# A change to a kernel

A Trainium2 kernel in raw Bass. Each change is traced through the code before it is run; then its result is given, and at the end why.

## The inputs

From the reference program:

~~~python
D_MODEL = 1024
BATCH = 1
SEQ = 256
DEPTH = 1
HEAD_DIM = 64
NSA_HEADS = 8
NSA_KV_GROUPS = 2
NSA_HPG = NSA_HEADS // NSA_KV_GROUPS
NSA_WIDTH = NSA_HEADS * HEAD_DIM
NSA_KV_COLS = NSA_KV_GROUPS * HEAD_DIM
FOX_HEADS = 8
FOX_WIDTH = FOX_HEADS * HEAD_DIM
CMP_BLOCK = 32
CMP_STRIDE = 16
CMP_HIDDEN = 256
SEL_BLOCK = 64
SEL_TOPN = 16
SEL_Q_BLOCK = 32
WINDOW = 512
Q_BLOCK = 128
N_EXPERTS = 32
TOP_K = 4
D_FF = D_MODEL
SWIGLU_LIMIT = 7.0
SWIGLU_ALPHA = 1.702
RMS_EPS = 1e-6
NEG_INF = -1e30
FORCED_SCORE = 1e9
S1 = NSA_WIDTH
S2 = S1 + 6 * NSA_KV_COLS
S3 = S2 + 3 * NSA_HEADS
S4 = S3 + 3 * FOX_WIDTH
S5 = S4 + FOX_HEADS
D_IN = S5 + 2 * D_MODEL
kernel_name = 'hybrid_nsa_fox_moe_block'
~~~

The reference program's inputs, by name, type and shape:

~~~text
x: float32 [1, 256, 1024]
g_attn: float32 [1, 1024]
w_in: float32 [1, 1024, 4896]
qn_nsa: float32 [1, 64]
kn_cmp: float32 [1, 64]
kn_sel: float32 [1, 64]
kn_win: float32 [1, 64]
pos_cmp_k: float32 [1, 32, 64]
w_ck1: float32 [1, 2048, 256]
b_ck1: float32 [1, 256]
w_ck2: float32 [1, 256, 64]
b_ck2: float32 [1, 64]
pos_cmp_v: float32 [1, 32, 64]
w_cv1: float32 [1, 2048, 256]
b_cv1: float32 [1, 256]
w_cv2: float32 [1, 256, 64]
b_cv2: float32 [1, 64]
b_nsa_gate: float32 [1, 24]
qn_fox: float32 [1, 64]
kn_fox: float32 [1, 64]
b_forget: float32 [1, 8]
w_up_nsa: float32 [1, 512, 1024]
w_up_fox: float32 [1, 512, 1024]
b_merge: float32 [1, 2048]
w_out: float32 [1, 1024, 1024]
g_mlp: float32 [1, 1024]
w_router: float32 [1, 1024, 32]
b_router: float32 [1, 32]
w_e_gate: float32 [1, 32, 1024, 1024]
b_e_gate: float32 [1, 32, 1024]
w_e_up: float32 [1, 32, 1024, 1024]
b_e_up: float32 [1, 32, 1024]
w_e_down: float32 [1, 32, 1024, 1024]
b_e_down: float32 [1, 32, 1024]
~~~

## The kernel

This version passes the check below. Parts that the changes do not touch are left out, as marked.

~~~python
import itertools
from contextlib import ExitStack
import concourse.bass as bass
from concourse import mybir
ALU = mybir.AluOpType
ACT = mybir.ActivationFunctionType
F32 = mybir.dt.float32
F32R = mybir.dt.float32r
I32 = mybir.dt.int32
AX = mybir.AxisListType
P = 128
T = 256
NT = T // P
D = 1024
KD = D // P
DH = 64
DE = DH + 1
HN = 8
G = 2
HF = 8
NC = 16
# ... lines 22 to 30 left out
RING = (3, 4, 5)
EX_ORDER = (7, 3, 6, 4, 5, 0, 1, 2)
EX_SLOTS = len(EX_ORDER)
IN_HEADS = EX_SLOTS
STEPS = 4
SLOPES = [2.0 ** (-8.0 * (h + 1) / HN) for h in range(HN)]
C_Q, C_KV = 0, 512
C_KW, C_GATE = 1024, 1280
C_FQ, C_FK, C_FV, C_FL, C_MERGE = 1304, 1816, 2328, 2840, 2848
R_GA, R_GM, R_PK, R_PV, R_BK1, R_BV1, R_BM = 0, 8, 16, 32, 48, 50, 52
R_QN, R_KC, R_KS, R_KW, R_QF, R_KF, R_ALL = 68, 69, 70, 71, 72, 73, 74
B_GATE, B_CK2, B_CV2, B_ROUTER, B_ALL = 0, 32, 96, 160, 192
def build(nc, a, out):
    with ExitStack() as ctx:
        def sb(name, shape, dt=F32):
            return ctx.enter_context(nc.sbuf_tensor(name, shape, dt))
        def sem(name):
            return ctx.enter_context(nc.semaphore(name))
        banks = [ctx.enter_context(nc.psum_tensor(f"bank{i}", [P, 512], F32)) for i in range(4)]
        bank45 = ctx.enter_context(nc.psum_tensor("bank45", [P, 2, 512], F32))
        bank67 = ctx.enter_context(nc.psum_tensor("bank67", [P, 2, 512], F32))
        PJ = [banks[0], banks[1]]
        S = [banks[2], banks[3]]
        TB = [bank45[:, 0, :], bank45[:, 1, :]]
        OB = [bank67[:, 0, :], bank67[:, 1, :]]
# ... lines 56 to 58 left out
        PROJ = [bank67[:, 0, :], bank67[:, 1, :], banks[2], banks[3]] + [banks[0], banks[1]] * 4
        LIFT = [banks[0], banks[1], banks[2], banks[3], bank67[:, 0, :], bank67[:, 1, :], banks[0], banks[1]]
        FIRST_BANKS = [banks[2], banks[0], bank67[:, 0, :], bank45[:, 0, :]]
        LOGITS = [banks[0], banks[2]]
        LAST_TURN = [TB[0], banks[2]]
        with ExitStack() as parts:
# ... lines 65 to 70 stand in the diff
            oT_hi = parts.enter_context(nc.sbuf_tensor("oT_hi", [P, 4, 2, T], F32R))
        xn = sb("xn", [P, NT, D])
# ... lines 73 to 75 left out
        with ExitStack() as parts:
            parts.enter_context(nc.sbuf_tensor("expert_rows", [P, 1536], F32))
            bias_parts = parts.enter_context(nc.sbuf_tensor("bias_parts", [P, 2, 512], F32R))
        OT_PLACE = (0, 3, 1, 2)
        heads = sb("heads", [P, 7200])
        hT = heads[:, 4096:6144].rearrange("p (k t) -> p k t", t=T)
        e_bias = heads[:, 2048:3072].rearrange("p (m n) -> p m n", m=2)
        late = ring[:, 6, :]
        work = sb("work", [P, 2304])
        vrow = rows[0:R_ALL, 3712:3712 + P]
# ... lines 86 to 89 left out
        ident = sb("ident", [P, P])
        causal = sb("causal", [P, T])
        upto = sb("upto", [P, P])
        before = upto
        ones = sb("ones", [P, P])
# ... lines 95 to 111 left out
        q_tok = rows[:, o:o + NT * HN * DH].rearrange("p (t i u d) -> p t i u d", t=NT, u=G, d=DH); o += NT * HN * DH
# ... lines 113 to 118 left out
        vs = xflat[:, 0:256].rearrange("p (t g d) -> p t g d", t=NT, g=G)
        vw = xflat[:, 256:512].rearrange("p (t g d) -> p t g d", t=NT, g=G)
        fv = xflat[:, 512:1536].rearrange("p (t h d) -> p t h d", t=NT, h=HF)
        kc_dup = xflat[:, 1536:2048].rearrange("p (t g u d) -> p t g u d", t=NT, g=G, u=2)
        vc_dup = late[:, 2048:2560].rearrange("p (t g u d) -> p t g u d", t=NT, g=G, u=2)
# ... lines 124 to 142 left out
        sq = [work[:, 512 * i:512 * i + 512] for i in range(2)]
# ... lines 144 to 148 left out
        def sm_(n, shape=None, **kw):
            v = small[:, cur[0]:cur[0] + n]
            cur[0] += n
            assert cur[0] <= 760
            return v.rearrange(shape, **kw) if shape else v
        ss = sm_(2); rr = sm_(2); minus_half = sm_(8)
        ssq = sm_(8); rrq = sm_(8)
        gates = sm_(64, "p (t n) -> p t n", t=NT)
# ... lines 157 to 162 left out
        lg = sm_(64, "p (t e) -> p t e", t=NT); top8 = sm_(16, "p (t e) -> p t e", t=NT)
        above = sm_(64, "p (t e) -> p t e", t=NT)
        tot = sm_(8)
# ... lines 166 to 171 stand in the diff
        ck64 = late[0:NC, 3456:3456 + G * DH]
        ck_sq = late[0:NC, 3600:3728]
# ... lines 174 to 176 left out
        brow = late[0:1, 1856:1856 + B_ALL]
# ... lines 178 to 189 left out
        combT = work[0:E, 1152:1408].rearrange("p (t q) -> p t q", t=NT)
        logits = work[:, 1472:1536].rearrange("p (t e) -> p t e", t=NT)
# ... lines 192 to 198 stand in the diff
        second_in, quarter_done = [sem(f"second_half_in{i}") for i in range(3)], sem("first_quarter_done")
        vrow_set, pool_step, consts_made = map(sem, ("vrow_set", "pool_step", "consts_made"))
        mean_made, inv_made = sem("mean_made"), sem("inv_made")
# ... lines 202 to 208 stand in the diff
        proj_done, proj_read_a, proj_read_v = sem("proj_done"), sem("proj_read_a"), sem("proj_read_v")
        gates_kept, gates_tanh, f_abs, f_exp, f_ln, f_neg = map(sem, (
            "gates_kept", "gates_tanh", "f_abs", "f_exp", "f_ln", "f_neg"))
        f_summed, f_placed = sem("f_summed"), sem("f_placed")
        kv_turned, blk_made, hid_done, hid_in, hid_tanh, hid_made, hid_rows, hid_turned = map(sem, (
            "kv_turned", "blk_made", "hid_done", "hid_in", "hid_tanh", "hid_made", "hid_rows", "hid_turned"))
        ck_done, ck_kept, ck_turned, ck_ready = map(sem, ("ck_done", "ck_kept", "ck_turned", "ck_ready"))
        turned, kept_a, kept_v = sem("turned"), sem("kept_a"), sem("kept_v")
        cs_done, cs_max, cs_exp, cp_made, cp_turned, cpT_made = map(sem, (
            "cs_done", "cs_max", "cs_exp", "cp_made", "cp_turned", "cpT_made"))
        s_done, s_max, p_made, p_scaled, p_turned, pT_made, o_done = map(sem, (
            "s_done", "s_max", "p_made", "p_scaled", "p_turned", "pT_made", "o_done"))
        merge_done, merge_made = sem("merge_done"), sem("merge_made")
        oT_hi_made, oT_lo_made, up_done, y_made, yT_hi_made, yT_lo_made, out_used, out_done = map(sem, (
# ... lines 223 to 244 left out
        WIDE = [([q_tok[:, t, i] for t in range(NT)], qT[:, i, :], scaled[:, 16 + i:17 + i]) for i in range(4)] \
            + [([k[:, t] for t in range(NT)], kT, gain_of(row)) for k, kT, row in ((ks_tok, ksT, R_KS), (kw_tok, kwT, R_KW))]
        N_WIDE = len(WIDE)
        UNITS = [(fk_tok, fkT, 2 * i, gain_of(R_KF)) for i in range(4)] \
# ... lines 249 to 252 left out
        INVERTED = [rr[:, 0:1], rr[:, 1:2]] + [rrq[:, 0:G]] * 4 + [rrq] * 5 + [ck_r[0:NC, :], rrq] \
            + [rr[:, 0:1], rr[:, 1:2]]
        N_INV = len(INVERTED)
        CHAIN = 2
        block = ctx.enter_context(nc.Block())
        w_in = a["w_in"][0].rearrange("(k p) n -> p k n", p=P)
# ... lines 259 to 277 left out
        slot_of = {name: RING[i % len(RING)] for i, name in enumerate(in_ring)}
        slot_of["cv1"] = IN_HEADS
        view, arrives, n_in = {}, {}, [0] * (EX_SLOTS + 1)
# ... lines 281 to 293 left out
        def low_of(j):
            if j in LOW_BY_VECTOR:
                return (lo_made_v, LOW_BY_VECTOR.index(j) + 1)
            return (lo_made, LOW_BY_GPSIMD.index(j) + 1)
# ... lines 298 to 332 left out
        def wait_block(eng, name):
            s, v = arrives[name]
            eng.wait_ge(ring_in[s], v)
# ... lines 336 to 347 left out
        ex_src = {"gate": "w_e_gate", "up": "w_e_up", "down": "w_e_down"}
        def col(ap, n):
# ... lines 350 to 365 stand in the diff
            for r0, nr, name in ((R_GM, 8, "g_mlp"), (R_BK1, 2, "b_ck1"), (R_BV1, 2, "b_cv1"), (R_BM, 16, "b_merge")):
                sp.dma_start(vrow[r0:r0 + nr, :], a[name][0].rearrange("(r n) -> r n", r=nr)).then_inc(vec_in, 16)
            for r0, name in ((R_QN, "qn_nsa"), (R_KC, "kn_cmp"), (R_KS, "kn_sel"), (R_KW, "kn_win"),
                             (R_QF, "qn_fox"), (R_KF, "kn_fox")):
                n = G if r0 in (R_QN, R_KC, R_KS, R_KW) else 1
                sp.dma_start(vrow[r0:r0 + 1, 0:n * DH].rearrange("r (u d) -> r u d", u=n),
                             a[name].unsqueeze(1).to_broadcast([1, n, DH])).then_inc(vec_in, 16)
            for r0, name in ((R_PK, "pos_cmp_k"), (R_PV, "pos_cmp_v")):
                sp.dma_start(vrow[r0:r0 + 16, :], a[name][0].rearrange("(r u) d -> r (u d)", u=2)).then_inc(vec_in, 16)
            load("kw", BLOCKS[1][1])
            load("q", BLOCKS[2][1])
            def load_late():
                sp.dma_start(w_c2[:, 0, :, :], a["w_ck2"][0].rearrange("(c p) n -> p c n", p=P)).then_inc(w_c2_in, 16)
                sp.dma_start(w_c2[:, 1, :, :], a["w_cv2"][0].rearrange("(c p) n -> p c n", p=P)).then_inc(w_c2_in, 16)
                sp.dma_start(w_r[:, :, :], a["w_router"][0].rearrange("(k p) n -> p k n", p=P)).then_inc(w_r_in, 16)
# ... lines 381 to 392 left out
            def load_quarters(h):
                s = EX_ORDER[ex_place("down", h, STEPS - 1) % EX_SLOTS]
                for i in range(2):
                    part = slice(2048 * i, 2048 * i + 2048)
                    sp.dma_start(ring[:, s, part], source("down", h, E - 1)[:, part]).then_inc((ring_in[s], last_in[h])[i], 16)
# ... lines 398 to 404 left out
            def load_as_used(m, h, e, place):
# ... lines 406 to 409 left out
                load_part(m, h, e, place, 0)
                sp.wait_ge(*user)
# ... lines 412 to 417 stand in the diff
                    sp.wait_ge(vrow_set, 1)
                    for user in ex_freed[ex_place(m, h, 0, True)]:
# ... lines 420 to 498 left out
            for c in range(2):
                for t in range(NT):
# ... lines 501 to 505 left out
                    dst = out[0, P * t:P * t + P, :].rearrange("p (h c n) -> p h c n", h=2, c=2)
# ... lines 507 to 509 left out
        def _(pool):
# ... lines 511 to 543 left out
            def invert():
                r = INVERTED[turn[0]]
# ... lines 546 to 553 stand in the diff
                                    compare_op=ALU.not_equal, fill=1.0, base=0,
                                    pattern=[[0, HN], [-1, NC]], channel_multiplier=1)
# ... lines 556 to 560 left out
            nc.gpsimd.memset(blk[0], 0.0)
            nc.gpsimd.memset(blk[1], 0.0)
# ... lines 563 to 569 stand in the diff
            for t in range(NT):
                invert()
            pool.wait_ge(last_added, 1)
            for i, (c, t, h) in enumerate(POOL_ADDS):
                o = 512 * h + 256 * c
                pool.wait_ge(spread_copied, i + 1)
                nc.gpsimd.tensor_tensor(x[:, t, o:o + 256], x[:, t, o:o + 256], by_pool[i], ALU.add).then_inc(pool_added, 1)
        @block.scalar
        def _(act):
            n = [0]
            def step(ins):
                n[0] += 1
                ins.then_inc(a_step, 1)
# ... lines 583 to 591 stand in the diff
                    wait_block(act, name)
                for w, (k, n) in parts:
                    last = nc.scalar.activation(w_hi[:, k, n], w, ACT.Copy)
                last.then_inc(hi_made, 1)
# ... lines 596 to 616 stand in the diff
                act.wait_ge(turned, n + 1)
                if n < N_WIDE:
                    _, dst, gain = WIDE[n]
                    ins = nc.scalar.activation(dst, TB[0][:, 0:T], ACT.Copy, scale=gain)
                else:
                    _, dst, h0, gain = UNITS[n - N_WIDE]
                    ins = nc.scalar.activation(dst[:, h0:h0 + 2, :], TB[0][0:DE, :].rearrange("p (h t) -> p h t", h=2), ACT.Copy,
                                               scale=gain[0:DE, :])
                ins.then_inc(kept_a, 1)
            def next_high(b):
                for k in range(KD):
                    if k < KD - 1:
                        act.wait_ge(chunk_used, (KD - 1) * b + k + 1)
                    else:
# ... lines 631 to 638 stand in the diff
                    act.wait_ge(cs_max, 1)
                    nc.scalar.activation(cp, cp, ACT.Exp).then_inc(cs_exp, 1)
                act.wait_ge(proj_done, i + 1)
                if i == 11:
                    keep_high(MERGE)
                    keep_unit_a(8)
                dve_before = i if i < 10 else 10
# ... lines 646 to 662 stand in the diff
                        nc.scalar.activation(fa[:, :, :], gates[:, :, 24:32], ACT.Abs).then_inc(f_abs, 1)
                        act.wait_ge(f_abs, 1)
                        nc.scalar.activation(fb[:, :, :], fa[:, :, :], ACT.Exp, scale=-1.0).then_inc(f_exp, 1)
# ... lines 666 to 679 stand in the diff
                                     bias=scaled[:, c:c + 1]).then_inc(merge_made, 1)
            keep_high(MERGE + 1)
# ... lines 682 to 690 left out
            def keep_high_o(mix):
                act.wait_ge(o_done, mix + 1)
                for j in range(2):
                    nc.scalar.activation(oT_hi[:, OT_PLACE[2 * mix + j]], OB[j].rearrange("p (k t) -> p k t", k=2),
                                         ACT.Copy).then_inc(oT_hi_made, 1)
# ... lines 696 to 760 left out
            for c in range(2):
                act.wait_ge(last_down, c + 1)
                nc.scalar.activation(e_y[:, 256 * c:256 * c + 256], LAST_DOWN[c][:, 256 * c:256 * c + 256], ACT.Copy).then_inc(y_kept, 1)
            for i, (c, t, h) in enumerate(POOL_ADDS):
                act.wait_ge(last_spread, 2 * NT * c + 2 * t + h + 1)
                nc.scalar.activation(by_pool[i], LAST_BANKS[c][t][h][:, 256 * c:256 * c + 256], ACT.Copy).then_inc(spread_copied, 1)
        @block.vector
        def _(dve):
# ... lines 769 to 772 left out
                dve.wait_ge(v_step, n[0])
            n_inv = [0]
# ... lines 775 to 793 stand in the diff
            keep_hT_tile(R_GA, [PJ[0], PJ[1], S[0], S[1]], 0, 0)
            def keep_low_tile(t, js=(0, 1)):
                q = slice(P * t, P * t + P)
                for j in js:
# ... lines 798 to 815 stand in the diff
            def head_mean(i, n_heads):
                dve.wait_ge(proj_read_a, i + 1)
                step(nc.vector.tensor_reduce(ssq[:, 0:n_heads], sq[i % 2][:, 0:n_heads * DH].rearrange("p (h d) -> p h d", d=DH),
                                             AX.X, ALU.add))
                nc.vector.tensor_scalar(rrq[:, 0:n_heads], ssq[:, 0:n_heads], 1.0 / DH, EPS, ALU.mult, ALU.add).then_inc(mean_made, 1)
# ... lines 821 to 836 stand in the diff
                dve.wait_ge(kv_turned, v + 1)
                tb = TB[v].rearrange("p (g t) -> p g t", g=G)
                for par in range(2):
                    lo = 64 * par
                    for half in range(2):
# ... lines 842 to 845 left out
                        dst = blk[v][lo:lo + 64, 8 * half:8 * half + 8, :, 0:NC - 1].rearrange("p m g i -> p g i m")
# ... lines 847 to 852 left out
            dve.wait_ge(gates_kept, 2)
# ... lines 854 to 858 left out
            nc.vector.tensor_tensor(fb[:, :, :], fa[:, :, :], gates[:, :, 24:32], ALU.subtract).then_inc(f_neg, 1)
            for h in range(HN):
                i, q = h % 4, slice(DH * (h // 4), DH * (h // 4) + DH)
                nc.vector.tensor_scalar(scaled[q, 16 + i:17 + i], vcol[q, R_QN:R_QN + 1], SCALE / SLOPES[h], None, ALU.mult)
# ... lines 863 to 870 stand in the diff
            scale_q(0)
            keep_low_chunks(3, (2, 3, 4, 5))
            head_mean(5, HN)
            keep_low_chunks(3, (6, 7))
# ... lines 875 to 880 stand in the diff
            keep_low_chunks(4, (2, 3))
            dve.wait_ge(hid_turned, 1)
# ... lines 883 to 893 left out
            def keep_unit(n):
                dve.wait_ge(turned, n + 1)
                if n < N_WIDE:
                    _, dst, gain = WIDE[n]
                    ins = nc.vector.tensor_scalar(dst, TB[1][:, 0:T], gain, None, ALU.mult)
                else:
                    _, dst, h0, gain = UNITS[n - N_WIDE]
# ... lines 901 to 907 left out
            nc.vector.scalar_tensor_tensor(out=hflat, in0=hid_b, scalar=1.0, in1=hid_a, op0=ALU.add, op1=ALU.mult).then_inc(hid_made, 1)
            head_scale(7, 0, HF, fk_tok[:, 1, :, 0:DH])
            dve.wait_ge(f_summed, 1)
            nc.vector.tensor_tensor(before[:, :], upto[:, :], ident[:, :], ALU.subtract).then_inc(order_made, 1)
            nc.vector.tensor_copy(b_router, OB[0][:, 32:64])
# ... lines 913 to 918 stand in the diff
            dve.wait_ge(ck_done, 1)
            step(nc.vector.tensor_copy(ck_sq, S[1][0:NC, 0:P]))
            step(nc.vector.tensor_tensor(ck_sq, ck_sq, ck_sq, ALU.mult))
            step(nc.vector.tensor_reduce(ck_ss[0:NC, :], ck_sq.rearrange("p (g d) -> p g d", g=G), AX.X, ALU.add))
            nc.vector.tensor_scalar(ck_r[0:NC, :], ck_ss[0:NC, :], 1.0 / DH, EPS, ALU.mult, ALU.add).then_inc(mean_made, 1)
# ... lines 924 to 926 left out
            dve.wait_ge(inv_made, n_inv[0] - 1)
            nc.vector.tensor_tensor(ck64.rearrange("p (g d) -> p g d", g=G), S[1][0:NC, 0:P].rearrange("p (g d) -> p g d", g=G),
                                    col(ck_r[0:NC, :], DH), ALU.mult)
            nc.vector.tensor_copy(vc16, S[1][0:NC, P:2 * P]).then_inc(ck_kept, 1)
# ... lines 931 to 934 left out
            for g in range(G):
                last = nc.vector.tensor_tensor(
                    v_block[:, :, g, :],
# ... lines 938 to 943 stand in the diff
            for t in range(NT):
                for u in range(G):
                    last = nc.vector.tensor_tensor(c4[:, t, 4 * u:4 * u + 4], S[u][:, 64 * t:64 * t + 64].rearrange("p (i c) -> p i c", c=NC),
# ... lines 947 to 952 left out
            nc.vector.tensor_tensor(c3, c3, col(csum, NC), ALU.subtract).then_inc(cs_max, 1)
# ... lines 954 to 969 left out
            def row_max(i, u):
                m = 2 * i + u
                mask, scale = causal, (-SLOPES[(i % 4) + 4 * u] if i < 8 else -1.0)
# ... lines 973 to 1191 left out
            def keep_x(i, u):
                if u % 2 == 0:
                    dst, c = ex_tail, 4
                else:
                    dst, c = ex_lead[((u + 1) // 2) % 2], 0
# ... lines 1197 to 1226 left out
            for c in range(2):
                for t in range(NT):
                    for h in range(2):
# ... lines 1230 to 1233 left out
                        nc.vector.tensor_tensor(x[:, t, o:o + 256], x[:, t, o:o + 256], LAST_BANKS[c][t][h][:, 256 * c:256 * c + 256],
                                                ALU.add).then_inc(last_added, 1)
        @block.tensor
        def _(pe):
            mm = nc.tensor.matmul
            def turn_rows(src, t, bank_list):
                for j in range(2):
                    for k in range(4):
                        c = P * (4 * j + k)
                        last = nc.tensor.transpose(bank_list[2 * t + j][:, P * k:P * k + P], src[:, t, c:c + P], ident[:, :])
                    last.then_inc(xn_turned, 1)
            pe.wait_ge(consts_made, 1)
            for _ in range(10):
                mm(OB[0][:, 0:P], ident[:, :], ident[:, :], start=True, stop=True)
# ... lines 1248 to 1255 stand in the diff
            def project(i, name, n, between={}):
                ps, t = PROJ[i], i % 2
                if i >= 4:
                    before_it = i - 3 if i < 6 else i - 1
                    pe.wait_ge(proj_read_a, before_it)
                    pe.wait_ge(proj_read_v, min(before_it, 10))
                b, q = i // 2, slice(P * t, P * t + P)
# ... lines 1263 to 1286 stand in the diff
            def turn_heads(n):
                if n >= 2:
# ... lines 1289 to 1292 left out
                else:
                    src, dst, h0, gain = UNITS[n - N_WIDE]
                    for h in range(2):
                        for t in range(NT):
                            last = nc.tensor.transpose(TB[n % 2][0:DE, 256 * h + P * t:256 * h + P * t + P],
# ... lines 1298 to 1315 stand in the diff
                        last.then_inc(chunk_used, 1)
# ... lines 1317 to 1323 stand in the diff
            for v in range(2):
                for g in range(G):
                    for t in range(NT):
                        last = nc.tensor.transpose(TB[v][:, 256 * g + P * t:256 * g + P * t + P],
                                                   (kc_dup, vc_dup)[v][:, t, g].rearrange("p u d -> p (u d)"), ident[:, :])
                last.then_inc(kv_turned, 1)
# ... lines 1330 to 1335 stand in the diff
            wait_block(pe, "ck1")
            wait_block(pe, "cv1")
# ... lines 1338 to 1346 left out
            nc.tensor.transpose(S[0][:, P:2 * P], hid_a, ident[:, :]).then_inc(hid_turned, 1)
# ... lines 1348 to 1361 left out
            for v in range(2):
                for g in range(G):
                    c0 = P * v + DH * g
# ... lines 1365 to 1376 left out
            def compressed_scores():
# ... lines 1378 to 1380 left out
                for t in range(NT):
                    for i in range(4):
                        for u in range(G):
                            c0 = 64 * t + NC * i
                            last = mm(S[u][:, c0:c0 + NC], qT[rows_of(u), i, P * t:P * t + P], kcT[rows_of(u), :], start=True, stop=True)
                last.then_inc(cs_done, 1)
            def turn_keys():
                pe.wait_ge(proj_read_v, 8)
# ... lines 1389 to 1392 left out
            pe.wait_ge(proj_read_v, 10)
            turn_heads(8)
            turn_heads(9)
            def merge(c, ks=range(KD)):
                if ks.start == 0:
                    if c >= 2:
# ... lines 1399 to 1404 stand in the diff
                    mm(PJ[c % 2][:, 0:T], w_hi[:, k, w], hT_hi[:, k, :], start=(k == 0), stop=False)
                    mm(PJ[c % 2][:, 0:T], w_hi[:, k, w], hT_lo[:, k, :], start=False, stop=False)
                    last = mm(PJ[c % 2][:, 0:T], w_lo[:, k, w], hT_hi[:, k, :], start=False, stop=(k == KD - 1))
# ... lines 1408 to 1468 left out
            def lift(c, mix):
# ... lines 1470 to 1480 left out
                ps = LIFT[c][:, T * mix:T * mix + T]
# ... lines 1482 to 1508 left out
            def out_piece(kk, t, halves=(0, 1)):
                q, w = slice(P * t, P * t + P), quarter(OUT + kk)
                for h in halves:
                    ps = (S, TB)[t][h][:, :].rearrange("p (a b) -> p a b", b=P)
# ... lines 1513 to 1782 left out
~~~

## The check

Each version is built for the chip and then run in the instruction-level simulator with its race detector on. The run must end, and the outputs must be finite and agree with the reference within bounds. A version can fail by a data race, a semaphore race, a deadlock, NaN or inf, wrong values, a read of memory that it has not written, or a refusal by the build. The simulator fills memory that was never written with NaN and refuses most reads of bytes that still belong to an earlier tile.

## Change 1, to the kernel above

~~~diff
--- before.py
+++ after.py
@@ -65,6 +65,8 @@
             w_hi, w_lo = (parts.enter_context(nc.sbuf_tensor(n, [P, KD, 512], F32R)) for n in ("w_hi", "w_lo"))
             hT_hi, hT_lo = (parts.enter_context(nc.sbuf_tensor(n, [P, KD, T], F32R)) for n in ("hT_hi", "hT_lo"))
         ring = sb("ring", [P, EX_SLOTS, 4096])
+        with ExitStack() as parts:
+            xT_hi, xT_lo = (parts.enter_context(nc.sbuf_tensor(n, [P, KD, T], F32R)) for n in ("xT_hi", "xT_lo"))
         spare = sb("spare", [P, 2, 4096])
         x = sb("x", [P, NT, D])
         with ExitStack() as parts:
@@ -166,6 +168,8 @@
         b_router = sm_(E)
         now = sm_(16)
         slopes = sm_(HN)
+        b_gate = sm_(32)
+        diag_r = work[:, 2048:2304].rearrange("p (t q) -> p t q", t=NT)
         assert cur[0] <= 760
         hid = late[:, 3072:3200].rearrange("p (v c n) -> p v c n", v=2, c=2)
         hid_a, hid_b = late[:, 3200:3328], late[:, 3328:3456]
@@ -192,7 +196,10 @@
         x_in = [sem(f"x_in{t}") for t in range(NT)]
         vec_in, small_in, ebias_in, bdown_in, out_sent = map(sem, (
             "vec_in", "small_in", "ebias_in", "bdown_in", "out_sent"))
-        gain_rows_in, kv_lead_in, w_c2_in, w_r_in = map(sem, ("gain_rows_in", "kv_lead_in", "w_c2_in", "w_r_in"))
+        gain_rows_in, w_c2_in, w_r_in = map(sem, ("gain_rows_in", "w_c2_in", "w_r_in"))
+        kv_in = [sem(f"kv_piece_in{i}") for i in range(4)]
+        diag_made, r_spread, h_scaled, hn_hi_made, hn_lo_made = map(sem, (
+            "diag_made", "r_spread", "h_scaled", "hn_hi_made", "hn_lo_made"))
         gain_turned, gain_kept = sem("gain_turned"), sem("gain_kept")
         ring_in = [sem(f"ring_in{i}") for i in range(EX_SLOTS)] + [sem("in_heads")]
         spare_in = [sem(f"spare_in{i}") for i in range(2)]
@@ -202,7 +209,7 @@
         order_made = sem("order_made")
         v_step, a_step, v_loop_step = sem("vector_step"), sem("scalar_step"), sem("vector_loop_step")
         vec_turned, vec_kept = sem("vec_turned"), sem("vec_kept")
-        xn_made, xn_turned, hT_made = sem("xn_made"), sem("xn_turned"), sem("hT_made")
+        xn_turned, hT_made = sem("xn_turned"), sem("hT_made")
         hT_hi_made, hT_lo_made = sem("hT_hi_made"), sem("hT_lo_made")
         hi_made, chunk_used = sem("hi_made"), sem("chunk_used")
         lo_made, lo_made_v = sem("low_made_by_gpsimd"), sem("low_made_by_vector")
@@ -350,16 +357,22 @@
             return ap.unsqueeze(2).to_broadcast([ap.shape[0], ap.shape[1], n])
         @block.sync
         def _(sp):
-            for t in range(NT):
+            def load_x(t):
                 sp.dma_start(x[:, t, :], a["x"][0, P * t:P * t + P, :]).then_inc(x_in[t], 16)
+            def load_kv(k0, k1, arrived):
+                sp.dma_start(view["kv"][:, k0:k1, :], w_in[:, k0:k1, C_KV:C_KV + 512]).then_inc(arrived, 16)
+            load_x(0)
+            load_kv(0, 1, kv_in[0])
+            load_kv(1, 2, kv_in[1])
+            load_x(1)
+            load_kv(2, 4, kv_in[2])
+            load_kv(4, 6, kv_in[3])
+            load_kv(6, 8, ring_in[slot_of["kv"]])
             def load(name, pieces):
                 for u, (src, c0, w) in enumerate(pieces):
                     part = slice(DH * u, DH * u + DH) if name == "up_nsa" else slice(0, P)
                     sp.dma_start(view[name][part, :, c0:c0 + w], src).then_inc(ring_in[slot_of[name]], 16)
             sp.wait_ge(vrow_set, 1)
-            sp.dma_start(vrow[R_GA:R_GA + 8, :], a["g_attn"][0].rearrange("(r n) -> r n", r=8)).then_inc(gain_rows_in, 16)
-            sp.dma_start(view["kv"][:, 0:4, :], w_in[:, 0:4, C_KV:C_KV + 512]).then_inc(kv_lead_in, 16)
-            sp.dma_start(view["kv"][:, 4:8, :], w_in[:, 4:8, C_KV:C_KV + 512]).then_inc(ring_in[slot_of["kv"]], 16)
             for c0, w, name in ((B_GATE, 24, "b_nsa_gate"), (B_GATE + 24, 8, "b_forget"), (B_CK2, DH, "b_ck2"),
                                 (B_CV2, DH, "b_cv2"), (B_ROUTER, E, "b_router")):
                 sp.dma_start(brow[:, c0:c0 + w], a[name]).then_inc(small_in, 16)
@@ -412,6 +425,8 @@
                 sp.dma_start(ring[:, EX_ORDER[n], 2048:4096], source(m, h, e)[:, 2048:4096]).then_inc(second_in[n], 16)
             def load_spares():
                 for h in range(2):
+                    if h == 0:
+                        sp.wait_ge(proj_done, 12)
                     sp.dma_start(spare[:, h, :], source("gate", h, E - STEPS)).then_inc(spare_in[h], 16)
             def expert_head(first, end):
                 for m, h in HEAD[first:end]:
@@ -546,8 +561,6 @@
                 turn[0] += 1
                 pool.wait_ge(mean_made, turn[0])
                 nc.gpsimd.tensor_tensor(r, r, minus_half[0:r.shape[0], 0:r.shape[1]], ALU.pow).then_inc(inv_made, 1)
-            for t in range(NT):
-                invert()
             step(nc.gpsimd.memset(spread[:, :], 0.0))
             nc.gpsimd.affine_select(out=spread[:, :].rearrange("p (h c) -> p h c", h=HN),
                                     in_=spread[:, :].rearrange("p (h c) -> p h c", h=HN),
@@ -563,7 +576,7 @@
             for h in range(HN):
                 nc.gpsimd.memset(slopes[:, h:h + 1], SLOPES[h])
             nc.gpsimd.memset(fq_tok[:, :, :, DH:DE], 1.0 / SCALE).then_inc(consts_made, 1)
-            for _ in range(N_INV - 2 * NT):
+            for _ in range(N_INV - NT):
                 invert()
             for j in LOW_BY_GPSIMD:
                 keep_low(pool, nc.gpsimd, j, lo_made)
@@ -583,9 +596,8 @@
                 act.wait_ge(a_step, n[0])
             def square_rows(t, squares):
                 nc.scalar.activation(squares, x[:, t, :], ACT.Square, accum_out=ss[:, t:t + 1]).then_inc(squared, 1)
-            for t in range(NT):
-                act.wait_ge(x_in[t], 16)
-                square_rows(t, heads[:, 2048 + D * t:2048 + D * t + D])
+            act.wait_ge(vrow_set, 1)
+            act.dma_start(vrow[R_GA:R_GA + 8, :], a["g_attn"][0].rearrange("(r n) -> r n", r=8)).then_inc(gain_rows_in, 16)
             def keep_high(j):
                 parts, names = split_piece(j)
                 for name in names:
@@ -596,21 +608,28 @@
             def keep_high_tile(t, j):
                 act.wait_ge(hT_made, 2 * t + j + 1)
                 k, q = slice(4 * j, 4 * j + 4), slice(P * t, P * t + P)
-                nc.scalar.activation(hT_hi[:, k, q], hT[:, k, q], ACT.Copy).then_inc(hT_hi_made, 1)
+                nc.scalar.activation(xT_hi[:, k, q], hT[:, k, q], ACT.Copy).then_inc(hT_hi_made, 1)
             def keep_high_lead(k):
-                act.wait_ge(kv_lead_in, 16)
+                act.wait_ge(kv_in[(0, 1, 2, 2, 3, 3)[k]], 16)
                 nc.scalar.activation(w_hi[:, k, :], view["kv"][:, k, :], ACT.Copy).then_inc(hi_made, 1)
             keep_high_tile(0, 0)
             keep_high_lead(0)
             keep_high_tile(0, 1)
-            for k in (1, 2, 3):
+            keep_high_lead(1)
+            keep_high_tile(1, 0)
+            keep_high_lead(2)
+            keep_high_tile(1, 1)
+            for k in (3, 4, 5):
                 keep_high_lead(k)
-            for k in (4, 5):
+            for k in (6, 7):
                 keep_high(k)
-            keep_high_tile(1, 0)
-            keep_high(6)
-            keep_high_tile(1, 1)
-            keep_high(7)
+            for t in range(NT):
+                act.wait_ge(x_in[t], 16)
+                square_rows(t, heads[:, 2048 + D * t:2048 + D * t + D])
+            def keep_high_normed(i):
+                act.wait_ge(h_scaled, i + 1)
+                ks = slice(2 * i, 2 * i + 2)
+                nc.scalar.activation(hT_hi[:, ks, :], hT[:, ks, :], ACT.Copy).then_inc(hn_hi_made, 1)
             def two(ap):
                 return ap.unsqueeze(2).to_broadcast([P, G, 2, DH])
             def keep_unit_a(n):
@@ -631,8 +650,13 @@
                         act.wait_ge(proj_done, 2 * b + 2)
                     keep_high(KD * (b + 1) + k)
             next_high(0)
+            act.wait_ge(inv_made, NT)
+            for t in range(NT):
+                last = nc.scalar.activation(diag_r[:, t, :], ident[:, :], ACT.Copy, scale=rr[:, t:t + 1])
+            last.then_inc(diag_made, 1)
             for i in range(12):
                 b, t, ps = i // 2, i % 2, PROJ[i]
+                r = rr[:, t:t + 1]
                 if t == 1 and 0 < b < 5:
                     next_high(b)
                 if i == 11:
@@ -646,17 +670,14 @@
                 if i >= 2 and b < 5:
                     act.wait_ge(proj_read_v, dve_before - 1)
                 if b == 0:
-                    if t == 0:
-                        act.wait_ge(xn_turned, 4)
                     kv = ps[:, :].rearrange("p (j g d) -> p j g d", j=4, g=G)
-                    nc.scalar.activation(kc_dup[:, t], two(kv[:, 0]), ACT.Copy)
-                    nc.scalar.activation(vc_dup[:, t], two(kv[:, 1]), ACT.Copy)
-                    nc.scalar.activation(vs[:, t], kv[:, 3], ACT.Copy)
-                    nc.scalar.activation(sq[i % 2][:, 0:P], ps[:, 256:384], ACT.Square).then_inc(proj_read_a, 1)
+                    nc.scalar.activation(kc_dup[:, t], two(kv[:, 0]), ACT.Copy, scale=r)
+                    nc.scalar.activation(vc_dup[:, t], two(kv[:, 1]), ACT.Copy, scale=r)
+                    nc.scalar.activation(vs[:, t], kv[:, 3], ACT.Copy, scale=r)
+                    nc.scalar.activation(sq[i % 2][:, 0:P], ps[:, 256:384], ACT.Square, scale=r).then_inc(proj_read_a, 1)
                 elif b == 1:
-                    nc.scalar.activation(vw[:, t], ps[:, 128:256].rearrange("p (g d) -> p g d", g=G), ACT.Copy)
-                    nc.scalar.activation(gates[:, t], ps[:, 256:288], ACT.Copy).then_inc(gates_kept, 1)
-                    nc.scalar.activation(sq[i % 2][:, 0:P], ps[:, 0:128], ACT.Square).then_inc(proj_read_a, 1)
+                    nc.scalar.activation(vw[:, t], ps[:, 128:256].rearrange("p (g d) -> p g d", g=G), ACT.Copy, scale=r)
+                    nc.scalar.activation(sq[i % 2][:, 0:P], ps[:, 0:128], ACT.Square, scale=r).then_inc(proj_read_a, 1)
                     if t == 1:
                         act.wait_ge(gates_kept, 2)
                         nc.scalar.activation(gate[:, :, :], gates[:, :, 0:24], ACT.Tanh, scale=0.5).then_inc(gates_tanh, 1)
@@ -666,14 +687,19 @@
                         act.wait_ge(f_exp, 1)
                         nc.scalar.activation(fa[:, :, :], fb[:, :, :], ACT.Ln, bias=1.0).then_inc(f_ln, 1)
                 elif b == 5:
-                    nc.scalar.activation(fv[:, t], ps[:, :].rearrange("p (h d) -> p h d", h=HF), ACT.Copy).then_inc(proj_read_a, 1)
+                    nc.scalar.activation(fv[:, t], ps[:, :].rearrange("p (h d) -> p h d", h=HF), ACT.Copy, scale=r).then_inc(proj_read_a, 1)
                 else:
-                    nc.scalar.activation(sq[i % 2], ps[:, :], ACT.Square).then_inc(proj_read_a, 1)
+                    nc.scalar.activation(sq[i % 2], ps[:, :], ACT.Square, scale=r).then_inc(proj_read_a, 1)
                 if i == 7:
                     act.wait_ge(hid_in, 1)
                     nc.scalar.activation(hid_b, hid_b, ACT.Tanh, scale=0.7978845608028654).then_inc(hid_tanh, 1)
                 if 7 <= i < 11:
+                    if i == 10:
+                        act.wait_ge(hn_lo_made, 4)
                     keep_unit_a(2 * (i - 7))
+                if i == 9:
+                    for j in range(4):
+                        keep_high_normed(j)
             def keep_merge(c):
                 act.wait_ge(merge_done, c + 1)
                 nc.scalar.activation(mergeT[:, c, :], PJ[c % 2][:, 0:T], ACT.Tanh, scale=0.5,
@@ -775,19 +801,12 @@
             def row_mean(t):
                 dve.wait_ge(squared, t + 1)
                 nc.vector.tensor_scalar(rr[:, t:t + 1], ss[:, t:t + 1], 1.0 / D, EPS, ALU.mult, ALU.add).then_inc(mean_made, 1)
-            def norm_row_tile(t):
-                n_inv[0] += 1
-                dve.wait_ge(inv_made, n_inv[0])
-                nc.vector.tensor_scalar(xn[:, t, :], x[:, t, :], rr[:, t:t + 1], None, ALU.mult).then_inc(xn_made, 1)
             def keep_hT_tile(gain_col, bank_list, base, t, js=(0, 1)):
                 for j in js:
                     dve.wait_ge(xn_turned, base + 2 * t + j + 1)
                     nc.vector.tensor_tensor(hT[:, 4 * j:4 * j + 4, P * t:P * t + P],
                                             bank_list[2 * t + j][:, :].rearrange("p (k q) -> p k q", k=4),
                                             col(vcol[:, gain_col + 4 * j:gain_col + 4 * j + 4], P), ALU.mult).then_inc(hT_made, 1)
-            row_mean(0)
-            norm_row_tile(0)
-            row_mean(1)
             dve.wait_ge(gain_turned, 1)
             nc.vector.tensor_copy(vcol[:, R_GA:R_GA + KD], TB[0][:, 0:KD]).then_inc(gain_kept, 1)
             dve.wait_ge(gain_kept, 1)
@@ -798,18 +817,30 @@
                     ks = slice(4 * j, 4 * j + 4)
                     dve.wait_ge(hT_made, 2 * t + j + 1)
                     dve.wait_ge(hT_hi_made, 2 * t + j + 1)
-                    nc.vector.tensor_tensor(hT_lo[:, ks, q], hT[:, ks, q], hT_hi[:, ks, q], ALU.subtract).then_inc(hT_lo_made, 1)
+                    nc.vector.tensor_tensor(xT_lo[:, ks, q], hT[:, ks, q], xT_hi[:, ks, q], ALU.subtract).then_inc(hT_lo_made, 1)
             def keep_low_chunks(b, chunks=range(KD)):
                 for k in chunks:
                     keep_low(dve, nc.vector, KD * b + k, lo_made_v)
-            keep_low_tile(0, (0,))
-            norm_row_tile(1)
-            keep_low_tile(0, (1,))
+            keep_low_tile(0)
+            keep_low_chunks(0, (0, 1))
             keep_hT_tile(R_GA, [PJ[0], PJ[1], S[0], S[1]], 0, 1)
             keep_low_tile(1)
-            keep_low_chunks(0)
+            keep_low_chunks(0, (2, 3, 4, 5, 6, 7))
+            for t in range(NT):
+                row_mean(t)
+                n_inv[0] += 1
             keep_low_chunks(1)
+            def scale_hT(i):
+                dve.wait_ge(r_spread, 1)
+                ks = slice(2 * i, 2 * i + 2)
+                nc.vector.tensor_tensor(hT[:, ks, :], hT[:, ks, :], OB[1][:, 0:T].unsqueeze(1).to_broadcast([P, 2, T]),
+                                        ALU.mult).then_inc(h_scaled, 1)
+            def keep_low_normed(i):
+                dve.wait_ge(hn_hi_made, i + 1)
+                ks = slice(2 * i, 2 * i + 2)
+                nc.vector.tensor_tensor(hT_lo[:, ks, :], hT[:, ks, :], hT_hi[:, ks, :], ALU.subtract).then_inc(hn_lo_made, 1)
             dve.wait_ge(vec_turned, 1)
+            nc.vector.tensor_copy(b_gate, TB[0][:, P:P + 32])
             step(nc.vector.tensor_copy(vcol[:, KD:R_ALL], TB[0][:, KD:R_ALL]))
             nc.vector.tensor_scalar(scaled[:, 0:16], vcol[:, R_BM:R_BM + 16], 0.5, None, ALU.mult)
             nc.vector.tensor_scalar(scaled[:, 20:21], vcol[:, R_QF:R_QF + 1], SCALE, None, ALU.mult).then_inc(vec_kept, 1)
@@ -821,16 +852,24 @@
                 n_inv[0] += 1
             def head_scale(i, c0, n_heads, dst):
                 dve.wait_ge(inv_made, n_inv[0])
-                nc.vector.tensor_tensor(dst, PROJ[i][:, c0:c0 + n_heads * DH].rearrange("p (h d) -> p h d", d=DH),
-                                        col(rrq[:, 0:n_heads], DH), ALU.mult).then_inc(proj_read_v, 1)
+                nc.vector.scalar_tensor_tensor(out=dst, in0=PROJ[i][:, c0:c0 + n_heads * DH].rearrange("p (h d) -> p h d", d=DH),
+                                               scalar=rr[:, i % 2:i % 2 + 1], in1=col(rrq[:, 0:n_heads], DH),
+                                               op0=ALU.mult, op1=ALU.mult).then_inc(proj_read_v, 1)
+            def keep_gates(t):
+                dve.wait_ge(proj_read_a, 3 + t)
+                nc.vector.scalar_tensor_tensor(out=gates[:, t], in0=PROJ[2 + t][:, 256:288], scalar=rr[:, t:t + 1], in1=b_gate,
+                                               op0=ALU.mult, op1=ALU.add).then_inc(gates_kept, 1)
             head_mean(0, G)
             head_scale(0, 256, G, ks_tok[:, 0])
             head_mean(1, G)
             head_scale(1, 256, G, ks_tok[:, 1])
+            keep_gates(0)
             head_mean(2, G)
             keep_low_chunks(2, (0, 1))
             head_scale(2, 0, G, kw_tok[:, 0])
-            keep_low_chunks(2, (2, 3, 4, 5, 6, 7))
+            keep_low_chunks(2, (2, 3, 4))
+            keep_gates(1)
+            keep_low_chunks(2, (5, 6, 7))
             head_mean(3, G)
             dve.wait_ge(consts_made, 2)
             def make_blocks(v):
@@ -863,8 +902,9 @@
             def scale_q(t):
                 dve.wait_ge(inv_made, n_inv[0])
                 for u in range(G):
-                    last = nc.vector.tensor_tensor(q_tok[:, t, :, u, :], PROJ[4 + t][:, 256 * u:256 * u + 256].rearrange("p (i d) -> p i d", d=DH),
-                                                   col(rrq[:, 4 * u:4 * u + 4], DH), ALU.mult)
+                    last = nc.vector.scalar_tensor_tensor(
+                        out=q_tok[:, t, :, u, :], in0=PROJ[4 + t][:, 256 * u:256 * u + 256].rearrange("p (i d) -> p i d", d=DH),
+                        scalar=rr[:, t:t + 1], in1=col(rrq[:, 4 * u:4 * u + 4], DH), op0=ALU.mult, op1=ALU.mult)
                 last.then_inc(proj_read_v, 1)
             head_mean(4, HN)
             keep_low_chunks(3, (0, 1))
@@ -875,6 +915,8 @@
             dve.wait_ge(hid_done, 1)
             nc.vector.tensor_copy(hid_a, S[0][:, 0:P]).then_inc(hid_rows, 1)
             scale_q(1)
+            scale_hT(0)
+            scale_hT(1)
             head_mean(6, HF)
             keep_low_chunks(4, (0, 1))
             head_scale(6, 0, HF, fk_tok[:, 0, :, 0:DH])
@@ -913,6 +955,8 @@
             nc.vector.tensor_copy(fk_tok[:, :, :, DH], OB[0][:, 0:16].rearrange("p (t h) -> p t h", t=NT)).then_inc(f_placed, 1)
             head_mean(8, HF)
             keep_unit(3)
+            scale_hT(2)
+            scale_hT(3)
             keep_low_chunks(5, (0, 1))
             head_scale(8, 0, HF, fq_tok[:, 0, :, 0:DH])
             keep_low_chunks(5, (2, 3, 4, 5))
@@ -938,6 +982,8 @@
                     S[1][:, DH * g:DH * g + DH].unsqueeze(1).to_broadcast([P, 4, DH]),
                     col(own_head[:, 4 * g:4 * g + 4], DH), ALU.mult)
             last.then_inc(ck_ready, 1)
+            for i in range(4):
+                keep_low_normed(i)
             dve.wait_ge(cs_done, 1)
             c4 = cp.rearrange("p (t h c) -> p t h c", t=NT, h=HN)
             c3 = cp.rearrange("p (n c) -> p n c", c=NC)
@@ -1248,8 +1294,8 @@
             pe.wait_ge(gain_rows_in, 16)
             nc.tensor.transpose(TB[0][:, 0:KD], vrow[0:KD, :], ident[0:KD, 0:KD]).then_inc(gain_turned, 1)
             def turn_tile(t):
-                pe.wait_ge(xn_made, t + 1)
-                turn_rows(xn, t, [PJ[0], PJ[1], S[0], S[1]])
+                pe.wait_ge(x_in[t], 16)
+                turn_rows(x, t, [PJ[0], PJ[1], S[0], S[1]])
             turn_tile(0)
             for _ in range(6):
                 mm(TB[1][:, 0:P], ident[:, :], ident[:, :], start=True, stop=True)
@@ -1263,24 +1309,20 @@
                 if t == 0:
                     for k in range(KD):
                         pe.wait_ge(hi_made, KD * b + k + 1)
-                        for h in (hT_hi, hT_lo):
-                            mm(ps[:, 0:n], h[:, k, q], w_hi[:, k, 0:n], start=(k == 0 and h is hT_hi), stop=False)
+                        for h in (xT_hi, xT_lo):
+                            mm(ps[:, 0:n], h[:, k, q], w_hi[:, k, 0:n], start=(k == 0 and h is xT_hi), stop=False)
                     for k in range(KD):
                         pe.wait_ge(*low_of(KD * b + k))
-                        last = mm(ps[:, 0:n], hT_hi[:, k, q], w_lo[:, k, 0:n], start=False, stop=(k == KD - 1))
+                        last = mm(ps[:, 0:n], xT_hi[:, k, q], w_lo[:, k, 0:n], start=False, stop=(k == KD - 1))
                 else:
                     for k in range(KD):
                         if k in between:
                             between[k]()
-                        mm(ps[:, 0:n], hT_hi[:, k, q], w_hi[:, k, 0:n], start=(k == 0), stop=False)
-                        mm(ps[:, 0:n], hT_lo[:, k, q], w_hi[:, k, 0:n], start=False, stop=False)
-                        last = mm(ps[:, 0:n], hT_hi[:, k, q], w_lo[:, k, 0:n], start=False, stop=(k == KD - 1))
+                        mm(ps[:, 0:n], xT_hi[:, k, q], w_hi[:, k, 0:n], start=(k == 0), stop=False)
+                        mm(ps[:, 0:n], xT_lo[:, k, q], w_hi[:, k, 0:n], start=False, stop=False)
+                        last = mm(ps[:, 0:n], xT_hi[:, k, q], w_lo[:, k, 0:n], start=False, stop=(k == KD - 1))
                         if k < KD - 1:
                             last.then_inc(chunk_used, 1)
-                if name == "kw":
-                    pe.wait_ge(consts_made, 2)
-                    pe.wait_ge(small_in, 16 * 5)
-                    last = mm(ps[:, 256:288], ones[0:1, :], brow[:, 0:32], start=False, stop=True, skip_group_check=True)
                 last.then_inc(proj_done, 1)
             def rows_of(u):
                 return slice(DH * u, DH * u + DH)
@@ -1298,18 +1340,29 @@
                                                        src[:, t, h0 + h, :], ident[:, :])
                 last.then_inc(turned, 1)
             def project_first():
-                for t in range(NT):
-                    for k in range(KD):
-                        if (t, k) == (0, 4):
-                            turn_tile(1)
+                def by_high(t, ks):
+                    for k in ks:
                         pe.wait_ge(hi_made, k + 1)
                         pe.wait_ge(hT_lo_made, 2 * t + k // 4 + 1)
-                        for h in (hT_hi, hT_lo):
-                            mm(PROJ[t][:, :], h[:, k, P * t:P * t + P], w_hi[:, k, :], start=(k == 0 and h is hT_hi), stop=False)
+                        for h in (xT_hi, xT_lo):
+                            mm(PROJ[t][:, :], h[:, k, P * t:P * t + P], w_hi[:, k, :], start=(k == 0 and h is xT_hi), stop=False)
+                def by_low(t, k):
+                    pe.wait_ge(*low_of(k))
+                    return mm(PROJ[t][:, :], xT_hi[:, k, P * t:P * t + P], w_lo[:, k, :], start=False, stop=(k == KD - 1))
+                by_high(0, (0, 1))
+                turn_tile(1)
+                for k in (0, 1):
+                    by_low(0, k)
+                by_high(0, (2, 3))
+                by_high(1, (0, 1, 2, 3))
+                for ks in ((4, 5), (6, 7)):
+                    for t in range(NT):
+                        by_high(t, ks)
                 for k in range(KD):
-                    pe.wait_ge(*low_of(k))
                     for t in range(NT):
-                        last = mm(PROJ[t][:, :], hT_hi[:, k, P * t:P * t + P], w_lo[:, k, :], start=False, stop=(k == KD - 1))
+                        if t == 0 and k < 2:
+                            continue
+                        last = by_low(t, k)
                         if k == KD - 1:
                             last.then_inc(proj_done, 1)
                     if k < KD - 1:
@@ -1317,7 +1370,10 @@
             project_first()
             pe.wait_ge(vec_in, 16 * 12)
             pe.wait_ge(gain_kept, 1)
-            nc.tensor.transpose(TB[0][:, 0:R_ALL], vrow[:, :], ident[0:R_ALL, 0:R_ALL]).then_inc(vec_turned, 1)
+            nc.tensor.transpose(TB[0][:, 0:R_ALL], vrow[:, :], ident[0:R_ALL, 0:R_ALL])
+            pe.wait_ge(consts_made, 2)
+            pe.wait_ge(small_in, 16 * 5)
+            mm(TB[0][:, P:P + 32], ones[0:1, :], brow[:, 0:32], start=True, stop=True).then_inc(vec_turned, 1)
             project(2, "kw", 288)
             pe.wait_ge(vec_kept, 1)
             pe.wait_ge(proj_read_a, 2)
@@ -1330,6 +1386,10 @@
             project(3, "kw", 288)
             project(4, "q", 512)
             project(5, "q", 512)
+            pe.wait_ge(diag_made, 1)
+            pe.wait_ge(proj_read_a, 2)
+            pe.wait_ge(proj_read_v, 2)
+            mm(OB[1][:, 0:T], ones[:, :], diag_r.rearrange("p t q -> p (t q)"), start=True, stop=True).then_inc(r_spread, 1)
             pe.wait_ge(blk_made, 2)
             pe.wait_ge(proj_read_a, 4)
             pe.wait_ge(proj_read_v, 4)
@@ -1399,6 +1459,7 @@
                         pe.wait_ge(merge_made, c - 1)
                     else:
                         pe.wait_ge(proj_read_a, 11 + c)
+                        pe.wait_ge(hn_lo_made, 4)
                     pe.wait_ge(*low_done(MERGE + c + 1))
                 w = quarter(MERGE + c)
                 for k in ks:
~~~

### Trace

1. The diff in order.
- `xT_hi`, `xT_lo` are allocated and released just before `spare`.
- `b_gate` (32 columns of `small`) and `diag_r` (`work[:, 2048:2304]`) are added.
- `kv_in[0..3]` replace `kv_lead_in`; `diag_made, r_spread, h_scaled, hn_hi_made, hn_lo_made` are new; `xn_made` goes.
- SP loads x and kv in pieces, and `load_spares` waits `proj_done` 12. ACT loads the gain rows.
- Pool drops the leading two inversions and lengthens its loop.
- ACT writes `xT_hi`, squares later, makes `diag_r`, scales its evacuations by `r`, and later writes `hT_hi`.
- DVE writes `xT_lo`, scales by `rr`, makes gates, scales `hT` and makes `hT_lo`.
- PE turns raw x, projects from xT, puts the gate bias in TB[0] and spreads r in OB[1]; merge waits `hn_lo_made`.

2. Space of the xT pair. Each is 8 × 256 × 4 = 8192 bytes, so the pair is 16384 bytes, exactly `spare[:, 0, :]` (4096 × 4). Could the spare DMA overwrite live operands? The last xT readers are project(10) and project(11); `sp.wait_ge(proj_done, 12)` stands before the h = 0 load, and matmuls complete in order. `spare[:, 1]` lies beyond the pair. `load_spares` formerly had no wait, so no early tenant of that half needed one there. Where it is called is left out; a load needed before projection 12 and queued behind it would hang.

3. kv arrival. Pieces cover chunks 0, 1, 2-3, 4-5, 6-7. `kv_in[(0, 1, 2, 2, 3, 3)[k]]` gives k=0→0, k=1→1, k=2,3→2, k=4,5→3; each semaphore has one DMA of 16. Chunks 6 and 7 go through `keep_high` and the ring semaphore, which still receives a single 16. The map agrees.

4. Does the opening cycle between ACT, DVE and PE close?
- PE turns x tile 0 after `x_in[0]`; DVE gives `hT_made` 1, 2; ACT gives `hT_hi_made` 1, `hi_made` 1, `hT_hi_made` 2, `hi_made` 2.
- DVE runs `keep_low_tile(0)` and low chunks 0 and 1, needing only these.
- PE runs `by_high(0, (0, 1))` on `hi_made` 2 and `hT_lo_made` 1, then `turn_tile(1)` gives `xn_turned` 3, 4.
- DVE makes `hT_made` 3, 4; ACT's `keep_high_tile(1, 0)` passes, then lead 2, then tile (1,1). `hT_lo_made` 3, 4 follow.
- PE's middle trip `by_high(1, (0, 1, 2, 3))` needs `hT_lo_made` 3 and `hi_made` 4. The last pair needs `hT_lo_made` 4 and `hi_made` 8.
No wait points back at its waiter.

5. Accumulation in project_first. PROJ[0] and PROJ[1] are separate banks. Each starts once, at k=0 with `xT_hi`, and stops at low k=7. Low chunks 0, 1 for t=0 are skipped later by `continue`; at k=0 and k=1 `last` is the t=1 matmul, after all users of that chunk. `chunk_used` rises seven times and `proj_done` twice. Each product is added once.

6. Inversions. Old trips were NT + (N_INV − 2·NT) = N_INV − NT; the new loop has N_INV − NT. Order stays rr0, rr1, then head means. DVE emits both `row_mean` calls and raises `n_inv` to 2 before `head_mean(0)`. Pool now passes `consts_made` first, and nothing printed there needs an inverse. ACT waits `inv_made` NT before `diag_r`, so every `scale=r` reads finished values. `next_high(0)` precedes that wait, but its last requirement, `proj_done` 2, does not depend on r.

7. The moved squares write `heads[:, 2048:4096]`. `hT` begins at 4096, so it is untouched. The slot `slot_of["cv1"] = IN_HEADS` suggests cv1 also lives in heads; if its DMA lands there, it must follow the squares. Formerly the squares preceded every `hi_made`; now they follow `hi_made` 8. A cv1 load gated by `squared` would be safe, one gated by chunk progress up to `hi_made` 8 would race. The view and the gating wait are left out, so this stays an open risk.

8. Gate bias. The bias matmul writes TB[0] columns 128:160 after the vector transpose in columns 0:74. Its `start=True` clears bits, not data, as the Trainium skill's PSUM page states, so the transposed data stays. `vec_turned` is on the later instruction, and matmuls complete in order. `b_gate` is copied before the `step` copy, whose completion is waited on, so the read-after-write in `keep_gates` is covered. The next TB[0] writer waits `vec_kept`, later on DVE.

9. `keep_gates(0)` waits `proj_read_a` 3 and `keep_gates(1)` waits 4, so ACT is out of banks[2] and banks[3] when DVE reads them. Reuse waits `proj_read_v` 4, the scale after both gates. Does `keep_gates(1)` before low chunks 5-7 of block 2 block project(3)? That uses block 1 weights; ACT refills for block 2 as chunks are used, then raises `proj_read_a` 4, needing only `proj_read_v` 2. ACT waits `gates_kept` 2 after that increment. It closes.

10. New operands. `scalar_tensor_tensor` has one PSUM tensor, a `[P,1]` scalar and an SBUF tensor, keeping to the one-PSUM-input limit. ACT writes (r·p)² before the head mean, and DVE forms p·r·rrq: the same algebra as normalising first.

11. The spread. The ones-by-diagonal product puts rr[q,t] at column 128t+q on every partition, matching `hT`'s token order. OB[1] was PROJ[1]; `proj_read_a` 2 and `proj_read_v` 2 free it. `scale_hT(0..3)` runs on chunk pairs; ACT's earlier hT reads were waited for (`hT_hi_made` 4). The calls for 2 and 3 come much later, after `f_placed`; the printed PE work between uses S[0]. Some PE lines there are left out.

12. Late hT split. At i=9 ACT waits `h_scaled` 1..4. DVE reaches the fourth after `proj_read_a` 9 and `turned` 4, both earlier than ACT's wait. At i=10 ACT waits `hn_lo_made` 4 before unit 6. DVE must first finish the ck part. Its `head_mean(9)` needs `proj_read_a` 10, and the low chunks of block 5 need `next_high(4)` at i=9. ACT also raises `proj_read_a` 11 before blocking. PE's ck instructions are printed ahead of `turn_heads(8)`, the first turn that needs unit 6 kept. No cycle appears. Merge c=0 waits `hn_lo_made` 4, which follows all `hn_hi_made`.

13. Possible overwrites of `hT` by kept units: unit 6 by ACT is held behind `hn_lo_made`. Odd units are DVE's, and the call position of unit 7 is partly left out. `xn` has no early normalised contents now, so dropping `xn_turned` 4 before `kc_dup` removes no needed order.

14. Weighing: the printed lines yield no certain fault. What remains are unseen placements: the cv1 load against the squares, `load_spares` in SP's order, and the `small` total with 32 more columns under its assertion. The riskiest new access is xT under `spare[:, 0]`, closed by `sp.wait_ge(proj_done, 12)`. The expected result is a pass, with a data race on heads as the main alternative.

Verdict before the run: it passes the check (chance of passing: 69 in 100).

### Result

The version passed the check. It also gave the right result on a Trainium2 chip.

## Why change 1 passed

A near version failed with a data race:

~~~text
PsumBankConflict: PSUM bank conflict (core 0): DVE READ(bank2) and the earlier Activation READ(bank2) both use PSUM bank 2, partitions 0-31, and nothing orders them: the earlier instruction is Activation instruction #35 and engine DVE is only synchronized with Activation instructions through #33.
Prior Instruction I-910 : ACT Activation out=[dt.float32@work_set:[[2304, 128], [1, 128]]] in=[dt.float32@bank2_set:[[512, 128], [1, 128]], 0, dt.float32@small_set+2:[[760, 128], [1, 1]], 0] func=ActivationFunctionType.Square  update:S[proj_read_a]++1
[cut]
~~~

From that version to this one:

~~~diff
--- before.py
+++ after.py
@@ -695,4 +695,6 @@
                     nc.scalar.activation(hid_b, hid_b, ACT.Tanh, scale=0.7978845608028654).then_inc(hid_tanh, 1)
                 if 7 <= i < 11:
+                    if i == 10:
+                        act.wait_ge(hn_lo_made, 4)
                     keep_unit_a(2 * (i - 7))
                 if i == 9:
@@ -855,5 +857,5 @@
                                                op0=ALU.mult, op1=ALU.mult).then_inc(proj_read_v, 1)
             def keep_gates(t):
-                dve.wait_ge(proj_done, 3 + t)
+                dve.wait_ge(proj_read_a, 3 + t)
                 nc.vector.scalar_tensor_tensor(out=gates[:, t], in0=PROJ[2 + t][:, 256:288], scalar=rr[:, t:t + 1], in1=b_gate,
                                                op0=ALU.mult, op1=ALU.add).then_inc(gates_kept, 1)
~~~

The easiest place to break is the gate evacuation. ACT reads `ps[:, 128:256]` and `ps[:, 0:128]` of PROJ[2] and PROJ[3] (`banks[2]`, `banks[3]`), and DVE now reads columns 256:288 of the same banks in `keep_gates`. The columns are disjoint, but the Trainium skill's PSUM page counts two reads by different engines on one bank and quadrant as a collision, so the order must be made by bank. `dve.wait_ge(proj_read_a, 3 + t)` makes it: that semaphore rises on ACT's last read, the Square, in a strict FIFO queue.

The near version waited `proj_done`, which orders DVE behind PE's matmuls but not behind ACT's Square. Before `keep_gates(0)` DVE had waited only for `proj_read_a` 2. The message says so: DVE was synchronized through Activation #33, while #35, I-910, is the Square reading 128 columns of bank2 with `small_set+2`, the `rr` scale. The message names only DVE's bank read; `keep_gates(0)` is the likely partner, being the line that differs.

Before the change ACT itself copied the gates, so its own queue ordered the reads. The other differing line, `act.wait_ge(hn_lo_made, 4)`, is not tied to this message; what it prevents was not run.

The trace in hindsight. The forecast was right. Step 9 decided it: it puts `proj_read_a` 3 and 4 ahead of DVE's reads of `banks[2]` and `banks[3]`, and finds no cycle through `gates_kept`. Step 14 ranked another access, `xT` under `spare[:, 0]`, as the riskiest. The result settles, for this check, the doubts in steps 2, 7 and 14: the call position of `load_spares`, the cv1 load against the later squares, and the `small` total. Steps 2, 7, 11, 12 and 13 rested in part on left-out lines.

To carry over. When a PSUM evacuation is split between ACT and DVE, check that the second reader waits for the first reader's last read of that bank, not merely for the matmul, even if the columns are disjoint.
